# A change to a kernel

A Trainium2 kernel in raw Bass. Each change is traced through the code before it is run; then its result is given, and at the end why.

## The inputs

From the reference program:

~~~python
D_MODEL = 1024
BATCH = 1
SEQ = 256
DEPTH = 2
N_MIXERS = 2
N_CONV_LAYERS = (DEPTH + 1) // 2
N_SSD_LAYERS = DEPTH // 2
RMS_EPS = 1e-6
FFN_RESIDUAL_WEIGHT = 0.5
D_FF = 2816
SC_WIDTH = 3
SSD_EXPAND = 2
D_INNER = SSD_EXPAND * D_MODEL
SSD_HEAD_DIM = 64
SSD_HEADS = D_INNER // SSD_HEAD_DIM
SSD_GROUPS = 8
SSD_HPG = SSD_HEADS // SSD_GROUPS
D_STATE = 128
SSD_CONV_WIDTH = 4
SSD_CONV_DIM = D_INNER + 2 * SSD_GROUPS * D_STATE
SSD_IN_DIM = D_INNER + SSD_CONV_DIM + SSD_HEADS
SSD_CHUNK = 128
N_MEM = 256
XA_HEADS = 4
XA_HEAD_DIM = D_MODEL // XA_HEADS
kernel_name = "hybrid_shortconv_ssd_macaron_memxattn"
~~~

The reference program's inputs, by name, type and shape:

~~~text
x: float32 [1, 256, 1024]
mem: float32 [1, 256, 1024]
ffn_norm: float32 [2, 2, 1024]
ffn_w_gate_up: float32 [2, 2, 1024, 5632]
ffn_w_down: float32 [2, 2, 2816, 1024]
mix_norm: float32 [2, 1024]
conv_w_in: float32 [1, 1024, 3072]
conv_kernel: float32 [1, 3, 1024]
conv_w_out: float32 [1, 1024, 1024]
ssd_w_in: float32 [1, 1024, 6176]
ssd_conv_kernel: float32 [1, 4, 4096]
ssd_conv_bias: float32 [1, 4096]
ssd_dt_bias: float32 [1, 32]
ssd_a_log: float32 [1, 32]
ssd_d_skip: float32 [1, 32]
ssd_gate_norm: float32 [1, 2048]
ssd_w_out: float32 [1, 2048, 1024]
xa_norm: float32 [2, 1024]
xa_mem_norm: float32 [2, 1024]
xa_w_q: float32 [2, 1024, 1024]
xa_w_kv: float32 [2, 1024, 2048]
xa_w_o: float32 [2, 1024, 1024]
final_norm: float32 [1024]
~~~

## The kernel

This version passes the check below. Parts that the changes do not touch are left out, as marked.

~~~python
from contextlib import ExitStack
import numpy as np
import concourse.bass as bass
from concourse import mybir
F32 = mybir.dt.float32
F32R = mybir.dt.float32r
ALU = mybir.AluOpType
ACT = mybir.ActivationFunctionType
AX = mybir.AxisListType
P = 128
SEQ = 256
D_MODEL = 1024
KT = D_MODEL // P
D_FF = 2816
FT = D_FF // P
# ... lines 16 to 18 left out
GROUPS = 8
HPG = 4
HD = 64
SSD_HEADS = GROUPS * HPG
CHUNK = 128
D_INNER = SSD_HEADS * HD
IT = D_INNER // P
GW = D_INNER // GROUPS
EPS = 1e-6
MASKED = -1e30
UNIT_W = KT * P
DOWN_W = FT // 2 * P
SLOTS = 4
AHEAD = 3
# ... lines 33 to 35 left out
C_SSDK = C_CONVK + KT * 3
C_SSDB = C_SSDK + 32 * 4
C_GATE = C_SSDB + 32
C_DTB = C_GATE + IT
C_ALOG = C_DTB + SSD_HEADS
C_DSKIP = C_ALOG + SSD_HEADS
C_EYE = C_DSKIP + SSD_HEADS
C_TRI = C_EYE + P
C_MASK = C_TRI + P
C_ALL = C_MASK + P
# ... lines 46 to 65 left out
def trunk(nc, x_t, mem_t, small, w_gu, w_down, w_conv_in, w_conv_out, w_z, w_xbc, w_dt, w_ssd_out,
# ... lines 67 to 71 left out
    with ExitStack() as ctx:
        def sb(name, shape, dt=F32):
            return ctx.enter_context(nc.sbuf_tensor(name, shape, dt))
        def sem(name):
            return ctx.enter_context(nc.semaphore(name))
        x = sb("x", [P, KT, SEQ])
        h_hi, h_lo = sb("h_hi", [P, KT, SEQ], F32R), sb("h_lo", [P, KT, SEQ], F32R)
        a_hi, a_lo = sb("a_hi", [P, FT, SEQ], F32R), sb("a_lo", [P, FT, SEQ], F32R)
# ... lines 80 to 86 left out
        k_hi, k_lo = sb("k_hi", [P, KT, N_MEM], F32R), sb("k_lo", [P, KT, N_MEM], F32R)
        v_hi, v_lo = sb("v_hi", [P, 2, D_MODEL], F32R), sb("v_lo", [P, 2, D_MODEL], F32R)
        decay = nc.alloc_sbuf_tensor_at("decay", [P, GROUPS, 2, HPG * CHUNK], F32, offset=mark + (-mark) % 32)
        mark = nc.sbuf_base
        mem = sb("mem", [P, KT, N_MEM])
# ... lines 92 to 98 left out
        m = over("m", [P, 2 * HPG * CHUNK])
# ... lines 100 to 102 left out
        cst = sb("cst", [P, C_ALL])
        ones = sb("ones", [P, P])
        ones_r, eye_r, tri_r, mask_r = (sb(n, [P, P], F32R) for n in ("ones_r", "eye_r", "tri_r", "mask_r"))
        ssq, sq = sb("ssq", [P, SEQ]), sb("sq", [P, SEQ])
        root, var, rms, rms_k, rms_mem = sb("root", [P, SEQ]), sb("var", [P, SEQ]), sb("rms", [P, SEQ]), sb("rms_k", [P, SEQ]), sb("rms_mem", [P, SEQ])
        t1_all, t2_all, gate_all = (sb(n, [P, 2, SEQ]) for n in ("t1", "t2", "gate"))
        t1, t2, gate = ([t[:, i] for i in range(2)] for t in (t1_all, t2_all, gate_all))
        padded = sb("padded", [P, 4 + SEQ])
        acc = [sb(f"acc{i}", [P, SEQ]) for i in range(2)]
        pt_hi, pt_lo = a_hi[:, 16:18, :], a_lo[:, 16:18, :]
        m_hi, m_lo = (a[:, 16:20, :].rearrange("p a n -> p (a n)") for a in (a_hi, a_lo))
        c_hi, c_lo = a_hi[:, 20:22, :], a_lo[:, 20:22, :]
        mx, neg_mx, tot, inv_tot = (sb(n, [P, 2]) for n in ("mx", "neg_mx", "tot", "inv_tot"))
        act_xbc = [raw[:, s, UNIT_W:UNIT_W + SEQ] for s in range(4)]
        b_hi, b_lo = (w[0][:, UNIT_W:UNIT_W + SEQ] for w in (w_hi, w_lo))
        bn_hi, bn_lo = (w[0][:, UNIT_W + SEQ:DOWN_W] for w in (w_hi, w_lo))
        xs_hi, xs_lo = (w[1][:, UNIT_W:UNIT_W + GW] for w in (w_hi, w_lo))
        st_hi, st_lo = (w[2][:, UNIT_W:UNIT_W + GW] for w in (w_hi, w_lo))
        xn_hi, xn_lo = sb("xn_hi", [P, 2, GW], F32R), sb("xn_lo", [P, 2, GW], F32R)
        xd = sb("xd", [P, 2, GW])
        normed = [t[:, i] for t in (t1_all, t2_all, gate_all, xd) for i in range(2)]
        y_off, xs = t1
# ... lines 125 to 131 stand in the diff
            c0 = UNIT_W + SEQ + i % 2 * 2 * H
            d[n] = raw[:, i // 2, c0:c0 + 2 * H].rearrange("p (c h) -> p c h", c=2)
        da_hi, da_lo = sb("da_hi", [P, 2, H], F32R), sb("da_lo", [P, 2, H], F32R)
        a_exp, e_acum, dsd, rest = (sb(n, [P, H]) for n in ("a_exp", "e_acum", "dsd", "rest"))
        bank = [ctx.enter_context(nc.psum_tensor(f"bank{i}", [P, 512], F32)) for i in range(8)]
        x_in, mem_in, cst_in, dt_in = sem("x_in"), sem("mem_in"), sem("cst_in"), sem("dt_in")
        landed = [sem(f"landed{s}") for s in range(SLOTS)]
        hi_ready, lo_ready = sem("hi_ready"), sem("lo_ready")
        unit_done = sem("unit_done")
        evac = [sem(f"evac{b}") for b in range(4)]
        silu_ready = sem("silu_ready")
        ahi_ready, a_ready = sem("ahi_ready"), sem("a_ready")
        x_ready = sem("x_ready")
        hhi_ready, h_ready = sem("hhi_ready"), sem("h_ready")
        ssq_step, ss_done = sem("ssq_step"), sem("ss_done")
        consts = sem("consts")
        var_ready, root_ready = sem("var_ready"), sem("root_ready")
        small_var_ready, small_root_ready = sem("small_var_ready"), sem("small_root_ready")
        ones_set, pads_set = sem("ones_set"), sem("pads_set")
        dve_step, act_step, pool_step = sem("dve_step"), sem("act_step"), sem("pool_step")
        mem_val, mem_hi, mem_lo = sem("mem_val"), sem("mem_hi"), sem("mem_lo")
        kv_hi = sem("kv_hi")
        s_done, max_ready, exp_ready, probs_ready = sem("s_done"), sem("max_ready"), sem("exp_ready"), sem("probs_ready")
        pt_done, pthi_ready, pt_ready = sem("pt_done"), sem("pthi_ready"), sem("pt_ready")
        o_done, ohi_ready, o_ready = sem("o_done"), sem("ohi_ready"), sem("o_ready")
        dt_done, dt_x, dt_e, dt_u, dt_ln, dt_a = (sem(n) for n in ("dt_done", "dt_x", "dt_e", "dt_u", "dt_ln", "dt_a"))
        wdt_hi_ready, wdt_ready = sem("wdt_hi_ready"), sem("wdt_ready")
        da_val, dahi_ready, da_ready = sem("da_val"), sem("dahi_ready"), sem("da_ready")
        acum_done, acum_ready, acum_exp, dsd_ready = sem("acum_done"), sem("acum_ready"), sem("acum_exp"), sem("dsd_ready")
        l_done, decay_ready = sem("l_done"), sem("decay_ready")
        normed_ready, conv_begun, xbc_ready, y_added = (sem(n) for n in ("normed_ready", "conv_begun", "xbc_ready", "y_added"))
        bhi_ready, b_ready = sem("bhi_ready"), sem("b_ready")
        cb_done, bnhi_ready, bn_ready = sem("cb_done"), sem("bnhi_ready"), sem("bn_ready")
        m_ready, mhi_ready, mlo_ready = sem("m_ready"), sem("mhi_ready"), sem("mlo_ready")
# ... lines 166 to 172 stand in the diff
        out_ready, out_landed = sem("out_ready"), sem("out_landed")
        def at_least(eng, s, value):
            if isinstance(value, int) and value <= 0:
                return
            eng.wait_ge(s, value)
        def gain(b, k):
            return cst[:, C_GAIN + b * KT + k:C_GAIN + b * KT + k + 1]
        def col(c0, i):
            return cst[:, c0 + i:c0 + i + 1]
# ... lines 182 to 190 left out
        def x_signal(phase, k):
            if phase in X_COUNT:
                return x_ready, X_COUNT[phase] + k + 1
            b, use = bank_use(phase, k)
            return evac[b], use + 1
        def a_out(k):
# ... lines 197 to 203 stand in the diff
        def _(sp):
            sp.dma_start(cst[:, :], small).then_inc(cst_in, 16)
            sp.dma_start(x[:, :, :], x_t).then_inc(x_in, 16)
            def load(n, src, i=0):
                at_least(sp, lo_ready, n - SLOTS + 1 + SLOTS * i)
                sp.dma_start(raw[:, n % SLOTS, 0:width[n]], src).then_inc(landed[n % SLOTS], 16)
# ... lines 210 to 238 left out
        def _(act):
            def copy(out, in_, scale=1.0):
                return nc.scalar.activation(out, in_, ACT.Copy, scale=scale)
            def split(n, i=0):
                if n >= n_units:
                    return
                s = n % SLOTS
                act.wait_ge(landed[s], 16 * (n // SLOTS + 1) + 16 * i)
                at_least(act, unit_done, n - SLOTS + 1 + SLOTS * i)
                copy(w_hi[s][:, 0:width[n]], raw[:, s, 0:width[n]]).then_inc(hi_ready, 1)
            def norm(b):
                act.wait_ge(var_ready, SS_INDEX[b] + 1)
                nc.scalar.activation(root[:, :], var[:, :], ACT.Sqrt).then_inc(root_ready, 1)
            def new_h(b, k):
                copy(h_hi[:, k, :], x[:, k, :], gain(b, k)).then_inc(hhi_ready, 1)
            def a_part(j, count, src, signal, i=None):
                act.wait_ge(*signal)
                copy(a_hi[:, j, :], src).then_inc(ahi_ready, 1)
            def ffn_unit(f, n, s, i, j_of, opening=False):
# ... lines 258 to 267 left out
                else:
                    copy(j_of(a_hi), t2[q][:, :]).then_inc(ahi_ready, 1)
# ... lines 270 to 290 left out
            def conv():
                n0 = first["conv_in"]
                for t in range(3 * KT):
# ... lines 294 to 296 left out
                    if t % 3 == 2:
                        b, use = bank_use("conv_in", t)
                        act.wait_ge(evac[b], use + 1)
                        copy(a_hi[:, t // 3, :], t2[t // 3 % 2][:, :]).then_inc(ahi_ready, 1)
                project_out("conv_out", 1)
            def attention(layer):
                n0 = first[f"q{layer}"]
                for s in range(24):
# ... lines 305 to 307 left out
                    if s < KT:
                        act.wait_ge(mem_val, KT * layer + s + 1)
                        copy(mn_hi[:, s, :], gate[s % 2][:, :]).then_inc(mem_hi, 1)
                        b, use = bank_use(f"q{layer}", s)
                        act.wait_ge(evac[b], use + 1)
                        copy(a_hi[:, KT + s, :], t2[s % 2][:, :]).then_inc(ahi_ready, 1)
                    elif s < 2 * KT:
                        act.wait_ge(unit_done, n0 + s + 1)
                        copy(k_hi[:, s - KT, :], bank[s % 4][:, 0:N_MEM]).then_inc(kv_hi, 1)
                    elif s % 2:
                        act.wait_ge(unit_done, n0 + s + 1)
                        c = (s - 2 * KT) // 2
                        for mt in range(2):
                            copy(v_hi[:, mt, c * 256:c * 256 + 256], bank[2 * (c % 2) + mt][:, 0:256]).then_inc(kv_hi, 1)
                    for h in range(HEADS):
                        if s == 11 + 2 * h:
                            act.wait_ge(max_ready, HEADS * layer + h + 1)
                            for tt in range(2):
                                nc.scalar.activation(probs[h][:, tt, :], bank[5][:, tt * 256:tt * 256 + 256], ACT.Exp,
                                                     bias=neg_mx[:, tt:tt + 1], accum_out=tot[:, tt:tt + 1]).then_inc(exp_ready, 1)
# ... lines 328 to 334 left out
            def pt_part(layer, h):
                act.wait_ge(pt_done, HEADS * layer + h + 1)
                at_least(act, o_done, HEADS * layer + h)
                copy(pt_hi[:, :, :], bank[6][:, 0:512].rearrange("p (a n) -> p a n", a=2)).then_inc(pthi_ready, 1)
            def o_part(layer, h):
                act.wait_ge(o_done, HEADS * layer + h + 1)
                copy(a_hi[:, 2 * h:2 * h + 2, :], bank[7][:, 0:512].rearrange("p (a n) -> p a n", a=2)).then_inc(ohi_ready, 1)
            def decays(l):
                g, c = l // 2, l % 2
                act.wait_ge(l_done, l + 1)
                for r in range(HPG):
                    hd = g * HPG + r
                    ins = nc.scalar.activation(decay[:, g, c, r * P:r * P + P], bank[5 + l % 2][:, r * P:r * P + P],
                                               ACT.Exp, bias=d["nacum"][:, c, hd:hd + 1])
                ins.then_inc(decay_ready, 1)
            def ssd():
                nz = first["z"]
                lcount = 0
                for s in range(16):
                    split(nz + s + AHEAD)
                    if s == 0:
                        norm(NORM_MIX1)
                        act.wait_ge(small_var_ready, 1)
                        nc.scalar.activation(root_n[:, :], var_n[:, :], ACT.Sqrt).then_inc(small_root_ready, 1)
                    if s == 1:
                        act.wait_ge(dt_x, 1)
                        nc.scalar.activation(d["e"][:, :, :], d["abs"][:, :, :], ACT.Exp, scale=-1.0).then_inc(dt_e, 1)
                        nc.scalar.activation(a_exp[:, :], cst[:, C_ALOG:C_ALOG + H], ACT.Exp).then_inc(dt_e, 1)
# ... lines 363 to 365 left out
                        copy(da_hi[:, :, :], d["da"][:, :, :]).then_inc(dahi_ready, 1)
                    if s % 2:
                        act.wait_ge(unit_done, nz + s + 1)
                        g = s // 2
                        for tt in range(2):
                            b = 2 * (g % 2) + tt
                            copy(z[:, tt, g * GW:g * GW + GW], bank[b][:, 0:GW], rms_n[:, tt:tt + 1]).then_inc(evac[b], 1)
                    if s == 2:
                        act.wait_ge(acum_ready, 2)
                        nc.scalar.activation(e_acum[:, :], d["nacum"][:, 1, :], ACT.Exp, scale=-1.0).then_inc(acum_exp, 1)
# ... lines 376 to 381 left out
                for k in range(KT):
                    act.wait_ge(normed_ready, k + 1)
                    copy(h_hi[:, k, :], normed[k]).then_inc(hhi_ready, 1)
                nx = first["xbc"]
                for t in range(SSD_STEPS):
# ... lines 387 to 392 stand in the diff
                        nc.scalar.activation(acc[t % 2][:, :], bank[q][:, 0:SEQ], ACT.Identity, bias=col(C_SSDB, t),
                                             scale=col(C_SSDK, 4 * t + 3)).then_inc(conv_begun, 1)
                    if 0 < t <= 4 * GROUPS:
                        silu_xbc(*divmod(t - 1, 4))
                    g = G - 1
                    if 0 <= g < GROUPS:
                        if q == 1:
                            act.wait_ge(cb_done, 2 * g + 2)
                            at_least(act, state_done, g)
                            copy(bn_hi, bank[6][:, 256:384]).then_inc(bnhi_ready, 1)
                        if q == 2:
                            act.wait_ge(xt_done, g + 1)
                            copy(xn_hi[:, :, :], bank[5][:, :].rearrange("p (a n) -> p a n", a=2)).then_inc(xnhi_ready, 1)
                        if q >= 2:
                            c = q - 2
                            at_least(act, y_done, g)
                            act.wait_ge(m_ready, 2 * g + c + 1)
                            copy(m_hi[:, c * 512:c * 512 + 512], m[:, c * 512:c * 512 + 512]).then_inc(mhi_ready, 1)
                        if q == 3:
                            act.wait_ge(xs_ready, g + 1)
# ... lines 413 to 443 stand in the diff
                    new_h(OUT_NORM["ssd_out"], k)
            def silu_xbc(G, q):
                b, use = bank_use("xbc", q)
                act.wait_ge(evac[b], use + G + 1)
                if q < 2:
                    at_least(act, b_ready, 2 * G)
                    at_least(act, cb_done, 2 * G)
# ... lines 451 to 463 stand in the diff
                new_h(0, k)
            for n in range(AHEAD):
                split(n)
            copy(eye_r[:, :], cst[:, C_EYE:C_EYE + P]).then_inc(consts, 1)
            copy(tri_r[:, :], cst[:, C_TRI:C_TRI + P]).then_inc(consts, 1)
            copy(mask_r[:, :], cst[:, C_MASK:C_MASK + P]).then_inc(consts, 1)
            act.wait_ge(ones_set, 1)
            copy(ones_r[:, :], ones[:, :]).then_inc(consts, 1)
# ... lines 472 to 477 left out
            copy(wdt_hi[:, :, :], wdt[:, :, :]).then_inc(wdt_hi_ready, 1)
# ... lines 479 to 484 left out
        def _(dve):
            chain = [0]
            def step(ins):
                chain[0] += 1
                ins.then_inc(dve_step, 1)
                dve.wait_ge(dve_step, chain[0])
            def tt(out, a, b, op=ALU.mult):
                return nc.vector.tensor_tensor(out, a, b, op)
            def stt(out, a, scalar, b, op0=ALU.mult, op1=ALU.mult):
                return nc.vector.scalar_tensor_tensor(out=out, in0=a, scalar=scalar, in1=b, op0=op0, op1=op1)
            def rest_of(lo, value, hi):
                return tt(lo, value, hi.bitcast(F32), ALU.subtract)
            def split(n, i=0):
                if n >= n_units:
                    return
                s = n % SLOTS
                dve.wait_ge(hi_ready, n + 1 + SLOTS * i)
                rest_of(w_lo[s][:, 0:width[n]], raw[:, s, 0:width[n]], w_hi[s][:, 0:width[n]]).then_inc(lo_ready, 1)
            def new_h(b, k):
                dve.wait_ge(hhi_ready, H_FIRST[b] + k + 1)
                stt(h_lo[:, k, :], x[:, k, :], gain(b, k), h_hi[:, k, :].bitcast(F32), op1=ALU.subtract).then_inc(h_ready, 1)
            def norm(b, out=None):
                dve.wait_ge(ss_done, SS_INDEX[b] + 1)
                out = (rms if out is None else out)[:, :]
                nc.vector.tensor_scalar(var[:, :], bank[4][:, 0:SEQ], 1.0 / D_MODEL, EPS, ALU.mult, ALU.add).then_inc(var_ready, 1)
                dve.wait_ge(root_ready, SS_INDEX[b] + 1)
                inverse_root(out, var[:, :], root[:, :])
            def inverse_root(out, v, root_v):
                step(nc.vector.reciprocal(out, root_v))
                step(tt(root_v, v, out))
                step(tt(root_v, root_v, out))
                step(nc.vector.tensor_scalar(root_v, root_v, -0.5, 1.5, ALU.mult, ALU.add))
                step(tt(out, out, root_v))
            def scaled(factor):
                step(nc.vector.tensor_scalar(rms_k[:, :], rms[:, :], factor, None, ALU.mult))
            def ffn_unit(f, n, s, i, j, opening=False):
# ... lines 521 to 527 left out
                if not up:
                    at_least(dve, silu_ready, FT * f + j - 1)
                    tt(t1[q][:, :], bank[b][:, 0:SEQ], rms[:, :]).then_inc(evac[b], 1)
                else:
                    dve.wait_ge(silu_ready, FT * f + j + 1)
                    at_least(dve, a_ready, FFN_A[f] + j - 1)
                    tt(t2[q][:, :], bank[b][:, 0:SEQ], gate[q][:, :]).then_inc(evac[b], 1)
# ... lines 535 to 547 left out
            def project_out(phase, per_tile, banks, with_scale):
                n0 = first[phase]
                for k in range(KT):
# ... lines 551 to 554 left out
                    if with_scale:
                        tt(acc[k % 2][:, :], bank[b][:, 0:SEQ], rms_k[:, :]).then_inc(evac[b], 1)
                        dve.wait_ge(evac[b], use + 1)
                        tt(x[:, k, :], x[:, k, :], acc[k % 2][:, :], ALU.add).then_inc(x_ready, 1)
                    else:
                        tt(x[:, k, :], bank[b][:, 0:SEQ], x[:, k, :], ALU.add).then_inc(evac[b], 1)
# ... lines 561 to 613 left out
            def attention(layer):
                n0 = first[f"q{layer}"]
                for s in range(24):
# ... lines 617 to 620 left out
                    if s < KT:
# ... lines 622 to 629 left out
                        tt(t2[s % 2][:, :], bank[b][:, 0:SEQ], rms_k[:, :]).then_inc(evac[b], 1)
# ... lines 631 to 660 left out
            def heads_over(t, g):
                return t[:, g * HPG:g * HPG + HPG].unsqueeze(2).broadcast_to((P, HPG, HD))
            def dt_chain():
# ... lines 664 to 669 left out
                nc.vector.tensor_scalar(d["u"][:, :, :], d["e"][:, :, :], 1.0, None, ALU.add).then_inc(dt_u, 1)
# ... lines 671 to 677 left out
                for c in range(2):
                    ins = stt(d["da"][:, c, :], d["sp"][:, c, :], -1.0, a_exp[:, :])
                ins.then_inc(da_val, 1)
                dve.wait_ge(dahi_ready, 1)
                rest_of(da_lo[:, :, :], d["da"][:, :, :], da_hi[:, :, :]).then_inc(da_ready, 1)
            def acum_chain():
                dve.wait_ge(acum_done, 1)
                nc.vector.tensor_scalar(d["nacum"][:, :, :], bank[7][:, 64:64 + 2 * H].rearrange("p (c h) -> p c h", c=2),
                                        -1.0, None, ALU.mult).then_inc(acum_ready, 1)
                dve.wait_ge(acum_ready, 1)
                tt(rest[:, :], bank[7][:, 128:128 + H], d["nacum"][:, 0, :], ALU.add).then_inc(acum_ready, 1)
            def ssd():
                nz = first["z"]
                for s in range(16):
                    split(nz + s + AHEAD)
                    if s == 0:
                        norm(NORM_MIX1)
                        nc.vector.tensor_scalar(var_n[:, :], bank[4][:, 256:260].rearrange("p (a b) -> p a b", a=2)[:, :, 0],
                                                1.0 / D_MODEL, EPS, ALU.mult, ALU.add).then_inc(small_var_ready, 1)
                        dve.wait_ge(small_root_ready, 1)
                        inverse_root(rms_n[:, :], var_n[:, :], root_n[:, :])
# ... lines 699 to 702 left out
                    if s == 3:
                        dve.wait_ge(acum_exp, 2)
                        tt(dsd[:, :], dsd[:, :], d["sp"][:, 0, :]).then_inc(dsd_ready, 1)
# ... lines 706 to 713 left out
                nx = first["xbc"]
                for t in range(SSD_STEPS):
                    G, q = divmod(t, 4)
                    g = G - 1
                    if 0 <= g < GROUPS and q == 3:
                        at_least(dve, y_added, g)
                        for c in range(2):
                            ins = tt(xd[:, c, :].rearrange("p (r n) -> p r n", r=HPG),
# ... lines 722 to 743 stand in the diff
                        for w in range(3):
                            late = 3 - w
                            ins = stt(o[:, late:SEQ], bank[q][:, 0:SEQ - late], col(C_SSDK, 4 * t + w), o[:, late:SEQ], op1=ALU.add)
                            if w < 2:
# ... lines 748 to 755 stand in the diff
                    if 0 <= g < GROUPS:
                        if q == 1:
                            dve.wait_ge(bnhi_ready, g + 1)
                            rest_of(bn_lo, bank[6][:, 256:384], bn_hi).then_inc(bn_ready, 1)
                        if q == 2:
                            dve.wait_ge(xnhi_ready, g + 1)
                            at_least(dve, xslo_ready, g)
                            tt(xs.rearrange("p (r n) -> p r n", r=HPG),
                               bank[5][:, 0:GW].rearrange("p (r n) -> p r n", r=HPG), heads_over(dsd, g)).then_inc(xs_ready, 1)
                        if q in (1, 2):
                            c = q - 1
                            dve.wait_ge(decay_ready, 2 * g + 2)
                            at_least(dve, mlo_ready, 2 * g)
                            for r in range(HPG):
                                hd = g * HPG + r
                                ins = stt(m[:, c * 512 + r * P:c * 512 + r * P + P], decay[:, g, c, r * P:r * P + P],
                                          d["sp"][:, c, hd:hd + 1], bank[6][:, c * P:c * P + P])
                            ins.then_inc(m_ready, 1)
                        if q == 2:
# ... lines 775 to 794 stand in the diff
                    tt(x[:, k, :], bank[b][:, k // 4 * SEQ:k // 4 * SEQ + SEQ], x[:, k, :], ALU.add).then_inc(evac[b], 1)
                    split(nx + SSD_UNITS + k + AHEAD)
                    new_h(OUT_NORM["ssd_out"], k)
            nc.vector.memset(ones[:, :], 1.0).then_inc(ones_set, 1)
            step(nc.vector.memset(padded[:, 0:4], 0.0))
# ... lines 800 to 802 left out
            for n in range(AHEAD):
                split(n)
# ... lines 805 to 813 left out
            attention(1)
            ffn(3)
            norm(NORM_FINAL)
            for k in range(KT):
                stt(a_out(k), x[:, k, :], gain(NORM_FINAL, k), rms[:, :]).then_inc(out_ready, 1)
# ... lines 819 to 824 stand in the diff
                    steps[0] += 1
                    return
                nc.gpsimd.tensor_tensor(sq[:, :], src, src, ALU.mult).then_inc(ssq_step, 1)
                steps[0] += 1
                pool.wait_ge(ssq_step, steps[0])
                nc.gpsimd.tensor_tensor(ssq[:, :], ssq[:, :], sq[:, :], ALU.add).then_inc(ssq_step, 1)
                steps[0] += 1
                pool.wait_ge(ssq_step, steps[0])
            def a_part(j, count, src):
                pool.wait_ge(ahi_ready, count + 1)
                nc.gpsimd.tensor_tensor(j(a_lo), src, j(a_hi).bitcast(F32), ALU.subtract).then_inc(a_ready, 1)
# ... lines 836 to 849 left out
            def project_out(phase):
                for k in range(KT):
                    pool.wait_ge(*x_signal(phase, k))
                    square_sum(x[:, k, :], k)
            def attention(layer):
# ... lines 855 to 860 stand in the diff
                    if G < GROUPS and q == 1:
# ... lines 862 to 874 stand in the diff
                            cols = slice((q - 2) * 512, (q - 2) * 512 + 512)
                            nc.gpsimd.tensor_tensor(m_lo[:, cols], m[:, cols], m_hi[:, cols].bitcast(F32), ALU.subtract).then_inc(mlo_ready, 1)
                        if q == 3:
# ... lines 878 to 885 stand in the diff
                        pool.wait_ge(ysum_ready, g + 1)
                        pool.wait_ge(zs_ready, g + 1)
                        nc.gpsimd.tensor_tensor(y[g % 2][:, :, :], y[g % 2][:, :, :], zs[:, :, :], ALU.mult).then_inc(y_ready, 1)
                project_out("ssd_out")
            pool.wait_ge(x_in, 16)
# ... lines 891 to 903 left out
        def _(pe):
# ... lines 905 to 910 left out
            def half(out, k):
                return out[:, k // 4 * SEQ:k // 4 * SEQ + SEQ]
            def unit(n, out, blocks, k0, r_hi, r_lo, start, stop, i=0, ready=None, check=False):
                s = n % SLOTS
                pe.wait_ge(lo_ready, n + 1 + SLOTS * i)
                for k in range(blocks):
# ... lines 917 to 919 left out
                    ins = three(out[:, 0:SEQ], w_hi[s][:, w], w_lo[s][:, w], r_hi[:, k0 + k, :], r_lo[:, k0 + k, :],
                                start and k == 0, stop and k == blocks - 1, check)
                ins.then_inc(unit_done, 1)
            def norm(b):
                pe.wait_ge(ssq_step, ssq_count(b))
                at_least(pe, var_ready, SS_INDEX[b])
                ins = mm(bank[4][:, 0:SEQ], ones[:, :], ssq[:, :], True, True)
                if b == NORM_MIX1:
                    for t in range(2):
                        ins = mm(bank[4][:, 256 + 2 * t:258 + 2 * t], ssq[:, t * P:t * P + P], ones[:, 0:2], True, True)
                ins.then_inc(ss_done, 1)
# ... lines 931 to 962 left out
            def scores(h):
                for t in range(2):
                    for k in range(2):
                        lq = slice(t * P, t * P + P)
                        ins = three(bank[5][:, t * 256:t * 256 + 256], a_hi[:, KT + 2 * h + k, lq], a_lo[:, KT + 2 * h + k, lq],
                                    k_hi[:, 2 * h + k, :], k_lo[:, 2 * h + k, :], k == 0, k == 1)
                ins.then_inc(s_done, 1)
            def turn(layer, h):
                pe.wait_ge(probs_ready, 2 * (HEADS * layer + h) + 2)
                at_least(pe, pt_ready, HEADS * layer + h)
                for mt in range(2):
                    for t in range(2):
                        ins = nc.tensor.transpose(bank[6][:, mt * 256 + t * P:mt * 256 + t * P + P],
                                                  probs[h][:, t, mt * P:mt * P + P], cst[:, C_EYE:C_EYE + P])
                ins.then_inc(pt_done, 1)
            def values(layer, h):
                pe.wait_ge(pt_ready, HEADS * layer + h + 1)
                at_least(pe, o_ready, HEADS * layer + h)
                for t in range(2):
                    cols = slice(h * HEAD_W + t * P, h * HEAD_W + t * P + P)
                    for mt in range(2):
                        ins = three(bank[7][:, t * SEQ:t * SEQ + SEQ], v_hi[:, mt, cols], v_lo[:, mt, cols],
                                    pt_hi[:, mt, :], pt_lo[:, mt, :], mt == 0, mt == 1)
                ins.then_inc(o_done, 1)
            def natural_unit(n, outs, k0, l_hi, l_lo, start, stop):
                s = n % SLOTS
                pe.wait_ge(lo_ready, n + 1)
                for k in range(4):
                    w = slice(k * 256, k * 256 + 256)
                    for t in range(2):
                        lt = slice(t * P, t * P + P)
                        ins = three(outs[t][:, 0:256], l_hi[:, k0 + k, lt], l_lo[:, k0 + k, lt], w_hi[s][:, w], w_lo[s][:, w],
                                    start and k == 0, stop and k == 3)
                ins.then_inc(unit_done, 1)
            def attention(layer):
# ... lines 998 to 1025 left out
                for t in range(KT):
# ... lines 1027 to 1029 left out
                    for k in range(KT):
# ... lines 1031 to 1033 left out
                        ins = three(out[:, 0:SEQ], w_hi[s][:, w], w_lo[s][:, w], a_hi[:, k, :], a_lo[:, k, :], k == 0, k == KT - 1)
                    ins.then_inc(unit_done, 1)
# ... lines 1036 to 1039 left out
            def decays(l):
# ... lines 1041 to 1044 left out
                for r in range(HPG):
                    hd = g * HPG + r
                    for part in (da_hi, da_lo):
                        ins = mm(out[:, r * P:r * P + P], part[:, c, hd:hd + 1].broadcast_to((P, P)), tri_r[:, :],
                                 False, r == HPG - 1 and part is da_lo, True)
                ins.then_inc(l_done, 1)
            def ssd():
                nz = first["z"]
                lcount = 0
                for s in range(16):
# ... lines 1055 to 1061 left out
                    if s == 0:
                        norm(NORM_MIX1)
                        pe.wait_ge(wdt_ready, 1)
                        for t in range(2):
                            lt = slice(t * P, t * P + P)
                            for k in range(KT):
                                ins = three(bank[7][:, t * H:t * H + H], h_hi[:, k, lt], h_lo[:, k, lt], wdt_hi[:, k, :], wdt_lo[:, k, :],
                                            k == 0, k == KT - 1)
                        ins.then_inc(dt_done, 1)
# ... lines 1071 to 1081 left out
                nx = first["xbc"]
                for t in range(SSD_STEPS):
                    G, q = divmod(t, 4)
                    if G < GROUPS:
                        unit(nx + t, free("xbc", t), KT, 0, h_hi, h_lo, True, True, ready=(h_ready, H_EXTRA) if t == 0 else None)
                    elif t < SSD_UNITS:
                        k = t - 4 * GROUPS
                        out = free("ssd_out", k) if k < 4 else bank[k % 4]
                        unit(nx + t, half(out, k), KT, 0, a_hi, a_lo, k < 4, False,
                             ready=(yt_ready, 0) if k == 0 else None, check=True)
                    g = G - 1
                    if 0 <= g < GROUPS and q == 0:
                        pe.wait_ge(b_ready, 2 * g + 2)
                        at_least(pe, m_ready, 2 * g)
                        at_least(pe, bn_ready, g)
                        if g == 0:
                            pe.wait_ge(decay_ready, 16)
                        for c in range(2):
                            lc = slice(c * P, c * P + P)
                            ins = three(bank[6][:, c * P:c * P + P], b_hi[:, lc], b_lo[:, lc], c_hi[:, g % 2, lc], c_lo[:, g % 2, lc],
# ... lines 1102 to 1109 stand in the diff
                        at_least(pe, yoff_ready, g)
                        pe.wait_ge(small_var_ready, 1)
                        three(bank[4][:, 0:GW], bn_hi, bn_lo, xs_hi, xs_lo, True, True).then_inc(state_done, 1)
                        pe.wait_ge(mlo_ready, 2 * g + 2)
                        pe.wait_ge(xn_ready, g + 1)
                        for c in range(2):
                            for r in range(HPG):
                                mc = slice(c * 512 + r * P, c * 512 + r * P + P)
                                xc = slice(r * HD, r * HD + HD)
# ... lines 1119 to 1125 stand in the diff
                    g = G - 1
                    if 0 <= g < GROUPS and q == 1:
                        pe.wait_ge(xbc_ready, 4 * g + 4)
                        if g == 0:
                            pe.wait_ge(decay_ready, 16)
                        at_least(pe, yt_ready, 2 * (g - 2))
                        for c in range(2):
                            for u in range(2):
# ... lines 1134 to 1149 stand in the diff
                         ready=(yt_ready, 0) if k == 0 else None, check=True)
            pe.wait_ge(cst_in, 16)
            pe.wait_ge(ones_set, 1)
            ffn(0)
            pe.wait_ge(consts, 4)
            project_conv = first["conv_in"]
            project("conv_in", NORM_MIX0, 3 * KT)
            for t in range(KT):
                unit(first["conv_out"] + t, free("conv_out", t), KT, 0, a_hi, a_lo, True, True,
# ... lines 1159 to 1200 left out
        np.eye(P, dtype=np.float32), upper, np.tril(np.full((P, P), MASKED, np.float32), -1)], axis=1)
# ... lines 1202 to 1225 left out
~~~

## The check

Each version is built for the chip and then run in the instruction-level simulator with its race detector on. The run must end, and the outputs must be finite and agree with the reference within bounds. A version can fail by a data race, a semaphore race, a deadlock, NaN or inf, wrong values, a read of memory that it has not written, or a refusal by the build. The simulator fills memory that was never written with NaN and refuses most reads of bytes that still belong to an earlier tile. The race detector takes semaphore waits and drains, with what follows from them, as order. Queue order serves between TensorE's matmuls and transposes, except in the row-tile case below; on another engine it does not order a compute instruction's write after an earlier compute instruction's read, whatever the distance. It also counts as data races, when nothing orders them, two engines on one PSUM bank and 32-partition quadrant, reads included; two matmuls from different row tiles of one tiling mode into one bank and quadrant; and two Pool instructions in which different Q7 cores both read or both write the same 16 partitions, the cores being counted from each operand's start partition. A wait on an engine's compute instruction covers its earlier compute instructions. Most reads of SBUF or PSUM bytes last written under another tensor's name are refused, padding included.

## Change 1, to the kernel above

~~~diff
--- before.py
+++ after.py
@@ -125,7 +125,7 @@
         y = [t2_all, sb("y1", [P, 2, GW])]
         sq_y, zs = sq, gate_all
         var_y, rms_y = sb("var_y", [P, 2]), sb("rms_y", [P, 2])
-        rms_n, var_n, root_n, sum_y = (sb(n, [P, 2]) for n in ("rms_n", "var_n", "root_n", "sum_y"))
+        rms_n, var_n, root_n, sum_y, root_y = (sb(n, [P, 2]) for n in ("rms_n", "var_n", "root_n", "sum_y", "root_y"))
         H = SSD_HEADS
         d = {n: sb("dt_" + n, [P, 2, H]) for n in ("sp", "nacum")}
         for i, n in enumerate(("x", "abs", "e", "u", "ln", "c", "inv", "da")):
@@ -166,7 +166,7 @@
         xt_done, xnhi_ready, xn_ready, xd_ready = sem("xt_done"), sem("xnhi_ready"), sem("xn_ready"), sem("xd_ready")
         xs_ready, xshi_ready, xslo_ready = sem("xs_ready"), sem("xshi_ready"), sem("xslo_ready")
         state_done, sthi_ready, st_ready = sem("state_done"), sem("sthi_ready"), sem("st_ready")
-        yoff_ready, ysum_ready = sem("yoff_ready"), sem("ysum_ready")
+        yoff_ready, ysum_ready, rmsy_ready = sem("yoff_ready"), sem("ysum_ready"), sem("rmsy_ready")
         y_done, yo_done, zs_ready, y_ready, ysq_ready, yn_ready = (
             sem(n) for n in ("y_done", "yo_done", "zs_ready", "y_ready", "ysq_ready", "yn_ready"))
         yt_done, yhi_ready, yt_ready = sem("yt_done"), sem("yhi_ready"), sem("yt_ready")
@@ -197,7 +197,7 @@
             return mem[:, k, :]
         H_FIRST = [KT * (b + (b > NORM_MIX1)) for b in range(LAST_NORM)]
         H_EXTRA = KT * (NORM_MIX1 + 1)
-        SSD_STEPS = 4 * (GROUPS + 3) + 1
+        SSD_STEPS = 4 * (GROUPS + 3) + 2
         SSD_UNITS = 4 * GROUPS + KT
         block = ctx.enter_context(nc.Block())
         @block.sync
@@ -387,6 +387,17 @@
                     G, q = divmod(t, 4)
                     if t < SSD_UNITS:
                         split(nx + t + AHEAD)
+                    g = G - 1
+                    if 0 <= g < GROUPS and q == 0:
+                        act.wait_ge(xbc_ready, 4 * g + 2)
+                        at_least(act, yo_done, g - 1)
+                        copy(c_hi[:, g % 2, :], act_xbc[1]).then_inc(bhi_ready, 1)
+                    g = G - 4
+                    if 0 <= g < GROUPS and q == 1:
+                        act.wait_ge(yt_done, g + 1)
+                        for u in range(2):
+                            j = 2 * g + u
+                            copy(a_hi[:, j, :], bank[5][:, u * SEQ:u * SEQ + SEQ], col(C_GATE, j)).then_inc(yhi_ready, 1)
                     if G < GROUPS:
                         act.wait_ge(unit_done, nx + t + 1)
                         at_least(act, xbc_ready, t - 1)
@@ -413,31 +424,21 @@
                             copy(xs_hi, xs).then_inc(xshi_ready, 1)
                     g = G - 2
                     if 0 <= g < GROUPS:
-                        if q == 0:
+                        if q == 1:
                             at_least(act, y_ready, g)
                             nc.scalar.activation(zs[:, :, :], z[:, :, g * GW:g * GW + GW], ACT.Silu).then_inc(zs_ready, 1)
-                        if q == 1:
+                        if q == 2:
                             act.wait_ge(state_done, g + 1)
                             at_least(act, yo_done, g)
                             copy(st_hi, bank[4][:, 0:GW]).then_inc(sthi_ready, 1)
                     g = G - 3
-                    if 0 <= g < GROUPS:
-                        if q == 0:
-                            act.wait_ge(y_ready, g + 1)
-                            for c in range(2):
-                                if g or c:
-                                    act.wait_ge(ysq_ready, 2 * g + c)
-                                nc.scalar.activation(sq_y[:, :], y[g % 2][:, c, :], ACT.Square,
-                                                     accum_out=sum_y[:, c:c + 1]).then_inc(ysq_ready, 1)
-                        if q == 2:
-                            act.wait_ge(small_var_ready, g + 2)
-                            nc.scalar.activation(root_n[:, :], var_y[:, :], ACT.Sqrt).then_inc(small_root_ready, 1)
-                    g = G - 4
-                    if 0 <= g < GROUPS and q == 0:
-                        act.wait_ge(yt_done, g + 1)
-                        for u in range(2):
-                            j = 2 * g + u
-                            copy(a_hi[:, j, :], bank[5][:, u * SEQ:u * SEQ + SEQ], col(C_GATE, j)).then_inc(yhi_ready, 1)
+                    if 0 <= g < GROUPS and q == 1:
+                        act.wait_ge(y_ready, g + 1)
+                        for c in range(2):
+                            if g or c:
+                                act.wait_ge(ysq_ready, 2 * g + c)
+                            nc.scalar.activation(sq_y[:, :], y[g % 2][:, c, :], ACT.Square,
+                                                 accum_out=sum_y[:, c:c + 1]).then_inc(ysq_ready, 1)
                 for k in range(KT):
                     split(nx + SSD_UNITS + k + AHEAD)
                     act.wait_ge(*x_signal("ssd_out", k))
@@ -451,13 +452,9 @@
                 else:
                     at_least(act, xt_done, G)
                 nc.scalar.activation(act_xbc[q], acc[q % 2][:, :], ACT.Silu).then_inc(xbc_ready, 1)
-                if q in (0, 2):
-                    act.wait_ge(xbc_ready, 4 * G + q // 2 + 1)
                 if q == 0:
+                    act.wait_ge(xbc_ready, 4 * G + 1)
                     copy(b_hi, act_xbc[0]).then_inc(bhi_ready, 1)
-                if q == 2:
-                    at_least(act, yo_done, G - 1)
-                    copy(c_hi[:, G % 2, :], act_xbc[1]).then_inc(bhi_ready, 1)
             act.wait_ge(cst_in, 16)
             act.wait_ge(x_in, 16)
             for k in range(KT):
@@ -722,22 +719,15 @@
                                      bank[5][:, c * GW:c * GW + GW].rearrange("p (r n) -> p r n", r=HPG),
                                      heads_over(cst[:, C_DSKIP:C_DSKIP + H], g))
                         ins.then_inc(xd_ready, 1)
-                    g = G - 3
-                    if 0 <= g < GROUPS and q == 3:
-                        dve.wait_ge(small_root_ready, g + 2)
-                        inverse_root(rms_y[:, :], var_y[:, :], root_n[:, :])
-                        for c in range(2):
-                            nc.vector.tensor_scalar(y[g % 2][:, c, :], y[g % 2][:, c, :], rms_y[:, c:c + 1], None,
-                                                    ALU.mult).then_inc(yn_ready, 1)
-                    if t < SSD_UNITS:
-                        split(nx + t + AHEAD)
                     g = G - 4
-                    if 0 <= g < GROUPS and q == 0:
+                    if 0 <= g < GROUPS and q == 1:
                         dve.wait_ge(yhi_ready, 2 * g + 2)
                         for u in range(2):
                             j = 2 * g + u
                             stt(a_lo[:, j, :], bank[5][:, u * SEQ:u * SEQ + SEQ], col(C_GATE, j),
                                 a_hi[:, j, :].bitcast(F32), op1=ALU.subtract).then_inc(yt_ready, 1)
+                    if t < SSD_UNITS:
+                        split(nx + t + AHEAD)
                     if G < GROUPS:
                         dve.wait_ge(conv_begun, t + 1)
                         o = acc[t % 2]
@@ -748,8 +738,14 @@
                                 step(ins)
                             else:
                                 ins.then_inc(evac[q], 1)
+                    g = G - 3
+                    if 0 <= g < GROUPS and q == 3:
+                        dve.wait_ge(rmsy_ready, g + 1)
+                        for c in range(2):
+                            nc.vector.tensor_scalar(y[g % 2][:, c, :], y[g % 2][:, c, :], rms_y[:, c:c + 1], None,
+                                                    ALU.mult).then_inc(yn_ready, 1)
                     g = G - 2
-                    if 0 <= g < GROUPS and q == 1:
+                    if 0 <= g < GROUPS and q == 2:
                         dve.wait_ge(sthi_ready, g + 1)
                         rest_of(st_lo, bank[4][:, 0:GW], st_hi).then_inc(st_ready, 1)
                     g = G - 1
@@ -775,20 +771,17 @@
                             rest_of(xn_lo[:, :, :], bank[5][:, :].rearrange("p (a n) -> p a n", a=2), xn_hi[:, :, :]).then_inc(xn_ready, 1)
                     g = G - 2
                     if 0 <= g < GROUPS:
-                        if q == 1:
+                        if q == 2:
                             dve.wait_ge(xd_ready, g + 1)
                             at_least(dve, yt_done, g - 1)
                             dve.wait_ge(y_done, g + 1)
                             tt(y[g % 2][:, :, :], bank[7][:, :].rearrange("p (a n) -> p a n", a=2), xd[:, :, :], ALU.add).then_inc(y_added, 1)
-                        if q == 3:
-                            dve.wait_ge(yo_done, g + 1)
-                            at_least(dve, y_ready, g)
-                            tt(y_off.rearrange("p (r n) -> p r n", r=HPG),
-                               bank[4][:, 256:512].rearrange("p (r n) -> p r n", r=HPG), heads_over(e_acum, g)).then_inc(yoff_ready, 1)
                     g = G - 3
-                    if 0 <= g < GROUPS and q == 1:
-                        dve.wait_ge(ysq_ready, 2 * g + 2)
-                        nc.vector.tensor_scalar(var_y[:, :], sum_y[:, :], 1.0 / GW, EPS, ALU.mult, ALU.add).then_inc(small_var_ready, 1)
+                    if 0 <= g < GROUPS and q == 0:
+                        dve.wait_ge(yo_done, g + 1)
+                        at_least(dve, y_ready, g)
+                        tt(y_off.rearrange("p (r n) -> p r n", r=HPG),
+                           bank[4][:, 256:512].rearrange("p (r n) -> p r n", r=HPG), heads_over(e_acum, g)).then_inc(yoff_ready, 1)
                 for k in range(KT):
                     dve.wait_ge(unit_done, nx + SSD_UNITS + k + 1)
                     b, use = bank_use("ssd_out", k)
@@ -819,6 +812,7 @@
         @block.gpsimd
         def _(pool):
             steps = [0]
+            chain = [0]
             def square_sum(src, k):
                 if k == 0:
                     nc.gpsimd.tensor_tensor(ssq[:, :], src, src, ALU.mult).then_inc(ssq_step, 1)
@@ -855,6 +849,20 @@
                 for k in range(KT):
                     a_part(lambda t, k=k: t[:, KT + k, :], Q_A[layer] + k, t2[k % 2][:, :])
                 project_out(f"o{layer}")
+            def inverse_root_y():
+                def step(ins, done=pool_step):
+                    ins.then_inc(done, 1)
+                    if done is pool_step:
+                        chain[0] += 1
+                        pool.wait_ge(pool_step, chain[0])
+                r, v, w = rms_y[:, :], var_y[:, :], root_y[:, :]
+                step(nc.gpsimd.tensor_scalar(v, sum_y[:, :], 1.0 / GW, EPS, ALU.mult, ALU.add))
+                step(nc.gpsimd.tensor_scalar(r.bitcast(mybir.dt.int32), v.bitcast(mybir.dt.int32), -0.5, float(0x5f3759df), ALU.mult, ALU.add))
+                for i in range(3):
+                    step(nc.gpsimd.tensor_tensor(w, v, r, ALU.mult))
+                    step(nc.gpsimd.tensor_tensor(w, w, r, ALU.mult))
+                    step(nc.gpsimd.tensor_scalar(w, w, -0.5, 1.5, ALU.mult, ALU.add))
+                    step(nc.gpsimd.tensor_tensor(r, w, r, ALU.mult), rmsy_ready if i == 2 else pool_step)
             def ssd():
                 for t in range(SSD_STEPS):
                     G, q = divmod(t, 4)
@@ -862,13 +870,13 @@
                         pool.wait_ge(bhi_ready, 2 * G + 1)
                         at_least(pool, cb_done, 2 * G)
                         nc.gpsimd.tensor_tensor(b_lo, act_xbc[0], b_hi.bitcast(F32), ALU.subtract).then_inc(b_ready, 1)
-                    if G < GROUPS and q == 3:
-                        pool.wait_ge(bhi_ready, 2 * G + 2)
-                        at_least(pool, yo_done, G - 1)
-                        nc.gpsimd.tensor_tensor(c_lo[:, G % 2, :], act_xbc[1], c_hi[:, G % 2, :].bitcast(F32),
-                                                ALU.subtract).then_inc(b_ready, 1)
                     g = G - 1
                     if 0 <= g < GROUPS:
+                        if q == 0:
+                            pool.wait_ge(bhi_ready, 2 * g + 2)
+                            at_least(pool, yo_done, g - 1)
+                            nc.gpsimd.tensor_tensor(c_lo[:, g % 2, :], act_xbc[1], c_hi[:, g % 2, :].bitcast(F32),
+                                                    ALU.subtract).then_inc(b_ready, 1)
                         if q >= 2:
                             at_least(pool, y_done, g)
                             pool.wait_ge(mhi_ready, 2 * g + q - 1)
@@ -878,8 +886,12 @@
                             pool.wait_ge(xshi_ready, g + 1)
                             at_least(pool, state_done, g)
                             nc.gpsimd.tensor_tensor(xs_lo, xs, xs_hi.bitcast(F32), ALU.subtract).then_inc(xslo_ready, 1)
-                    g = G - 2
-                    if 0 <= g < GROUPS and q == 3:
+                    g = G - 3
+                    if 0 <= g < GROUPS and q == 2:
+                        pool.wait_ge(ysq_ready, 2 * g + 2)
+                        at_least(pool, yn_ready, 2 * g)
+                        inverse_root_y()
+                    if 0 <= g < GROUPS and q == 0:
                         pool.wait_ge(yoff_ready, g + 1)
                         pool.wait_ge(y_added, g + 1)
                         nc.gpsimd.tensor_tensor(y[g % 2][:, 1, :], y[g % 2][:, 1, :], y_off, ALU.add).then_inc(ysum_ready, 1)
@@ -1102,8 +1114,18 @@
                                         True, True)
                         ins.then_inc(cb_done, 1)
                         nc.tensor.transpose(bank[6][:, 256:384], act_xbc[0][:, 0:P], cst[:, C_EYE:C_EYE + P]).then_inc(cb_done, 1)
+                    g = G - 4
+                    if 0 <= g < GROUPS and q == 0:
+                        pe.wait_ge(yn_ready, 2 * g + 2)
+                        pe.wait_ge(xn_ready, min(g + 3, GROUPS))
+                        pe.wait_ge(xd_ready, min(g + 3, GROUPS))
+                        for u in range(2):
+                            for c in range(2):
+                                ins = nc.tensor.transpose(bank[5][:, u * SEQ + c * P:u * SEQ + c * P + P],
+                                                          y[g % 2][:, c, u * P:u * P + P], cst[:, C_EYE:C_EYE + P])
+                        ins.then_inc(yt_done, 1)
                     g = G - 2
-                    if 0 <= g < GROUPS and q == 0:
+                    if 0 <= g < GROUPS and q == 1:
                         at_least(pe, y_added, g)
                         pe.wait_ge(bn_ready, g + 1)
                         pe.wait_ge(xslo_ready, g + 1)
@@ -1119,7 +1141,7 @@
                                 ins = three(bank[7][:, c * GW + r * HD:c * GW + r * HD + HD], m_hi[:, mc], m_lo[:, mc],
                                             xn_hi[:, c, xc], xn_lo[:, c, xc], True, True)
                         ins.then_inc(y_done, 1)
-                    if 0 <= g < GROUPS and q == 2:
+                    if 0 <= g < GROUPS and q == 3:
                         pe.wait_ge(st_ready, g + 1)
                         three(bank[4][:, 256:512], c_hi[:, g % 2, P:2 * P], c_lo[:, g % 2, P:2 * P], st_hi, st_lo,
                               True, True).then_inc(yo_done, 1)
@@ -1134,16 +1156,6 @@
                                 ins = nc.tensor.transpose(bank[5][:, c * 256 + u * P:c * 256 + u * P + P],
                                                           act_xbc[2 + u][:, c * P:c * P + P], cst[:, C_EYE:C_EYE + P])
                         ins.then_inc(xt_done, 1)
-                    g = G - 3
-                    if 0 <= g < GROUPS and q == 3:
-                        pe.wait_ge(yn_ready, 2 * g + 2)
-                        pe.wait_ge(xn_ready, min(g + 3, GROUPS))
-                        pe.wait_ge(xd_ready, min(g + 3, GROUPS))
-                        for u in range(2):
-                            for c in range(2):
-                                ins = nc.tensor.transpose(bank[5][:, u * SEQ + c * P:u * SEQ + c * P + P],
-                                                          y[g % 2][:, c, u * P:u * P + P], cst[:, C_EYE:C_EYE + P])
-                        ins.then_inc(yt_done, 1)
                 for k in range(KT):
                     out = bank[k] if k < 4 else free("ssd_out", k)
                     unit(nx + SSD_UNITS + k, half(out, k), KT, KT, a_hi, a_lo, False, True,
~~~

### Trace

1. Hunks, in order.
- New tile root_y [P,2]; new semaphore rmsy_ready; SSD_STEPS goes from 45 to 46.
- ACT: the c_hi copy moves from silu_xbc to t=4g+4. The a_hi gate copy moves to t=4g+17, silu of z to t=4g+9, st_hi to t=4g+10, squares to t=4g+13. The Sqrt is gone.
- DVE: inverse_root of rms_y is gone. yn stays at t=4g+15 but waits rmsy_ready. The a_lo step moves to t=4g+17, st_lo and y_added to t=4g+10, y_off to t=4g+12. var_y is gone.
- Pool: new inverse_root_y at t=4g+14 on sum_y, var_y, rms_y, root_y with pool_step. c_lo moves to t=4g+4 and the y sum and gate product to t=4g+12.
- PE: transposes of y into bank 5 move to t=4g+16, state and y products (banks 4, 7) to t=4g+9, yo to t=4g+11.

2. Loop length. The last group is g=7: PE transposes at t=44 (G=11, q=0), ACT and DVE a_hi/a_lo at t=45. `4 * (GROUPS + 3) + 2` is 46, so t=45 runs.
The first ssd_out unit is at t=32 and needs a_hi 0..7, that is g=3, whose yt_ready comes at DVE t=29. In order.

3. b/c parts. Does b_ready still count b then c? Pool: b_lo(0) at t=1, c_lo(0) at t=4, b_lo(1) at t=5. bhi_ready follows the same order on ACT: t=1, 4, 5 (b_hi inside silu_xbc at t=5, after the c_hi at t=4). The waits 2G+1 and 2g+2 match.
c_hi reads act_xbc[1] after `xbc_ready, 4 * g + 2`, the count of silu (g,1). Overwriting act_xbc[1] by silu (g+1,1) at t=4g+6 waits b_ready 2(g+1), which includes c_lo(g), itself behind c_hi(g).
The two-deep c_hi: c_hi(g+2) is written at t=4g+12 after yo_done g+1; yo(g) is at PE t=4g+11. c_lo has the same wait.

4. Does PE cb at t=4g+4 deadlock with c_hi at that same t? ACT issues c_hi before its own unit_done wait, needing yo_done g-1 from PE t=4g+3. Pool does c_lo before the gate product in that step. PE then gets b_ready 2g+2. No cycle.

5. Chain of one group, middle g=3. PE state and y at t=21 wait yoff_ready 3 (DVE t=20), y_added 3 (DVE t=18), bn_ready 4 (DVE t=17), xslo_ready 4 and mlo_ready 8 (Pool t=19). ACT st_hi and DVE st_lo at t=22: ACT first does m_hi for group 4, c=0, needing m_ready 9 from DVE t=21, earlier than DVE's sthi wait. PE yo at t=23 waits st_ready 4. DVE y_off at t=24, Pool sum and product at t=24, ACT squares at t=25, Pool root at t=26, DVE yn at t=27, PE transposes at t=28, ACT/DVE at t=29.
Each wait points to an earlier step, or to one issued earlier in the same step. For g=0 the at_least guards vanish. For g=7 the steps run 37 to 45.

6. PE order at q=1: state and y of g stand before xt(g+1). xn_hi(g+1) on ACT waits xt_done g+2, and a wait covers PE's earlier y(g) reads. xt(g') at t=4g'+5 waits yt_ready 2(g'-2). That is group g'-3, done at DVE t=4g'+5, ahead of DVE's other work in the step; ACT's matching copy precedes its unit_done wait. For g'=4 the wait is 4, and group 1 is transposed at PE t=20, before xt at t=21. It resolves.

7. PSUM banks. Bank 5 is rewritten at t=4g+16 after xn_ready and xd_ready g+3, from DVE t=4g+14 and t=4g+15; DVE reads only after yhi_ready, ACT after yt_done. Capped by min for g≥6.
Bank 4: st_hi(g+1) waits state_done, itself behind yoff_ready g+1; DVE st_lo waits sthi_ready; yo waits st_ready.
Bank 6: DVE m follows its bnhi_ready wait, so ACT's read does not meet it. Bank 7: y products wait y_added g; y_added waits y_done g+1.

8. y[g%2]. y_added(g+2) at DVE t=4g+18 waits yt_done g+1 from PE t=4g+16. y_off(g) waits y_ready g, so Pool has read the previous one. zs(g+1) at ACT t=4g+13 waits y_ready g+1. Closed.

9. sum_y is now read by Pool. ACT squares of g+1 wait y_ready g+2, carried by a Pool instruction after inverse_root_y(g), whose first step was also waited on. No write overtakes the read.
sq_y is ordered by ysq_ready between its two uses.

10. Pool arithmetic. v is written, then r's bits = -0.5·bits(v)+0x5f3759df. The Trainium skill's GPSIMD page says the ordinary elementwise path computes in fp32. Bits near 1e9 round by about 32 to 64 units, a relative error near 1e-5, dwarfed by the guess's own 3 percent. Three Newton passes, w=v·r·r, w=1.5-0.5w, r=w·r, reach fp32 accuracy. v ≥ EPS is positive. All operands are SBUF [P,2], 4-byte, and root_y is written at the first `step(...w, v, r...)` before being read.

11. Pool ordering. Each step but the last waits pool_step at chain[0]; 12 per group (14 operations... recounted: 2+12=14, less the last, 13). The last signals rmsy_ready only. The next group writes v, whose last read was waited on. It writes r and w only after `at_least(pool, yn_ready, 2 * g)`, and yn waited rmsy_ready g. DVE waits g+1, one increment per group. All operands start at partition 0, so Q7 cores keep their own partitions.
Whether left-out Pool lines already raise pool_step cannot be seen; no printed line does.

12. Removed waits: small_root_ready past 1 and small_var_ready past 1 have no remaining printed waiter; PE's wait for small_var_ready stays at 1, set by the norm. root_n is not touched again.

13. Weighing: no printed fault. The riskiest new access is Pool's read of sum_y and rewrite of rms_y, closed by the ysq_ready and yn_ready waits and by y_ready on ACT. Residual risks are the int32 tensor_scalar on Pool and hidden use of pool_step. The forecast is a pass.

Verdict before the run: it passes the check (chance of passing: 84 in 100).

### Result

The version passed the check.

## Why change 1 passed

A near version failed with a data race:

~~~text
RaceCondition: Single-core race (core 0)
WRITE(xn_hi) without proper synchronization with prior op READ(xn_hi) which is PE instruction #8101, but this WRITE is only synchronized with PE instructions through #8098.
Prior Instruction I-11547 :  PE Matmult out=[dt.float32@bank7_set:[[512, 128], [1, 64]]] in=[dt.float32r@xn_hi_set:[[512, 128], [1, 64]], dt.float32r@a_lo_set+4096:[[5632, 128], [1, 128]]] start_tensor_calc=False stop_tensor_calc=True tile_size=(128, 128) tile_position=(0, 0) 
[cut]
~~~

From that version to this one (the hunks that bear on the fault; 8 others are left out):

~~~diff
--- before.py
+++ after.py
@@ -1113,15 +1125,4 @@
                                                           y[g % 2][:, c, u * P:u * P + P], cst[:, C_EYE:C_EYE + P])
                         ins.then_inc(yt_done, 1)
-                    g = G - 1
-                    if 0 <= g < GROUPS and q == 1:
-                        pe.wait_ge(xbc_ready, 4 * g + 4)
-                        if g == 0:
-                            pe.wait_ge(decay_ready, 16)
-                        at_least(pe, yt_ready, 2 * (g - 2))
-                        for c in range(2):
-                            for u in range(2):
-                                ins = nc.tensor.transpose(bank[5][:, c * 256 + u * P:c * 256 + u * P + P],
-                                                          act_xbc[2 + u][:, c * P:c * P + P], cst[:, C_EYE:C_EYE + P])
-                        ins.then_inc(xt_done, 1)
                     g = G - 2
                     if 0 <= g < GROUPS and q == 1:
@@ -1145,4 +1146,15 @@
                         three(bank[4][:, 256:512], c_hi[:, g % 2, P:2 * P], c_lo[:, g % 2, P:2 * P], st_hi, st_lo,
                               True, True).then_inc(yo_done, 1)
+                    g = G - 1
+                    if 0 <= g < GROUPS and q == 1:
+                        pe.wait_ge(xbc_ready, 4 * g + 4)
+                        if g == 0:
+                            pe.wait_ge(decay_ready, 16)
+                        at_least(pe, yt_ready, 2 * (g - 2))
+                        for c in range(2):
+                            for u in range(2):
+                                ins = nc.tensor.transpose(bank[5][:, c * 256 + u * P:c * 256 + u * P + P],
+                                                          act_xbc[2 + u][:, c * P:c * P + P], cst[:, C_EYE:C_EYE + P])
+                        ins.then_inc(xt_done, 1)
                 for k in range(KT):
                     out = bank[k] if k < 4 else free("ssd_out", k)
~~~

The tightest spot is `xn_hi`, a single buffer. The change moves the y products of group g on PE from q == 0 to q == 1, the step that also transposes x of group g+1 into bank 5. ACT overwrites `xn_hi` after `act.wait_ge(xt_done, g + 1)`; its `at_least(act, y_done, g)` comes only after that copy.

In the passing version the products stand before the transposes in PE's order, so `xt_done` also covers their reads. The rule, from the check's text, is that a wait on an engine's compute instruction covers its earlier compute instructions. Before the change the products ran one step earlier, which gave the same cover.

The near version issues the transposes first, so `xt_done` says nothing of the products. While `G < GROUPS`, ACT's `act.wait_ge(unit_done, nx + t + 1)` at q == 2 still covers them, because PE issues that unit after the products of the step before. At t = 34 (G = 8) that wait is absent, and the wait in `split` reaches only the unit of t = 33, which PE issues before the products. ACT's latest cover for the last `xn_hi` copy is then `at_least(act, state_done, g)`, met at q == 1 before the `bn_hi` copy. The message fits: synchronised only through #8098, likely the last state matmul. The unsynchronised read is #8101, which writes `bank7` and reads `xn_hi` with `a_lo_set+4096`, the start of `m_lo` (16 · 256 = 4096). That is the product of c = 0, r = 0. The other differing hunks are not printed; they are described above as not bearing on the fault.

The trace in hindsight. The forecast was right. Step 6 decided it: "state and y of g stand before xt(g+1)", with the ACT wait on `xt_done` covering the earlier reads. Step 11 corrects its own "12 per group" to 13 `pool_step` increments, which is the count in the code: 2 + 12 less the last. Step 13 ranked Pool's `sum_y` and `rms_y` as riskiest, whereas the near version broke at step 6's pair. The pass settles the two doubts left open as far as the check goes: the int32 bitcast `tensor_scalar` on Pool was accepted and accurate enough, and the left-out lines do not upset `pool_step`. What the chip does with that operation was not run.

To carry over. When blocks on one engine move into the same step, find each single buffer whose overwriter waits on one block's semaphore while another block reads it, and check that the reader is issued before the signalling block.
